# Multi-layer network mixing retention, differential attention, SSD, window and cross attention

A Trainium2 kernel in Tile, and a series of changes to it. Each change is traced through the code, then its result is given.

`Net` keeps the activations `x` in SBUF and a transposed copy split into `xh` and `xl`, so that each product with a weight is three matmuls in `mm3`. Weights are requested in advance in `asked`, loaded by DMA into `wraw` tiles, split by ScalarE and VectorE, and handed out first in, first out by `take`. The code is written out by `run`, which interleaves a main generator with lanes of smaller generators; a yielded number stands for time (a positive one moves the shared clock on, a negative one makes only its own lane wait) and a yielded function for a condition. Tile derives the semaphores from the tiles that each instruction reads and writes, and a tile's slot is reused once its last reader is done. PSUM tiles of tag `mm` share four slots, and most SBUF scratch comes from small rotating tags such as `t4`, `q2` and `rt`.

## The inputs

The reference program's inputs, by name, type and shape:

~~~text
x: float32 [1, 512, 1024]
w_in_even: float32 [1, 1024, 3584]
w_out_even: float32 [1, 1024, 1024]
w_in_odd: float32 [1, 1024, 3072]
w_out_odd: float32 [1, 1024, 1024]
lam_q1: float32 [1, 64]
lam_k1: float32 [1, 64]
lam_q2: float32 [1, 64]
lam_k2: float32 [1, 64]
subln_g: float32 [1, 128]
rel_bias: float32 [32, 8]
w_up: float32 [2, 1024, 5632]
conv_w: float32 [2, 3, 5632]
conv_b: float32 [2, 5632]
w_down: float32 [2, 2816, 1024]
ln1_g: float32 [2, 1024]
ln1_b: float32 [2, 1024]
ln2_g: float32 [2, 1024]
ln2_b: float32 [2, 1024]
mem_2: float32 [1, 256, 1024]
norm_mix_g_2: float32 [1, 1024]
w_in_2: float32 [1, 1024, 8768]
conv_w_2: float32 [1, 5, 3072]
conv_b_2: float32 [1, 3072]
dt_bias_fwd_2: float32 [1, 32]
dt_bias_bwd_2: float32 [1, 32]
a_log_fwd_2: float32 [1, 32]
a_log_bwd_2: float32 [1, 32]
d_skip_2: float32 [1, 32]
ssd_norm_g_2: float32 [1, 2048]
attn_sink_2: float32 [1, 16]
w_branch_ssd_2: float32 [1, 2048, 1024]
w_branch_attn_2: float32 [1, 1024, 1024]
w_mix_out_2: float32 [1, 1024, 1024]
norm_xattn_g_2: float32 [1, 1024]
norm_mem_g_2: float32 [1, 1024]
w_xattn_q_2: float32 [1, 1024, 1024]
w_xattn_kv_2: float32 [1, 1024, 2048]
w_xattn_out_2: float32 [1, 1024, 1024]
norm_ffn_g_2: float32 [1, 1024]
w_ffn_in_2: float32 [1, 1024, 5632]
w_ffn_out_2: float32 [1, 2816, 1024]
norm_final_g_2: float32 [1024]
~~~

## The kernel

This version passes the check below. Parts that the changes do not touch are left out, as marked.

~~~python
import math
from contextlib import ExitStack
import numpy as np
import concourse.bass as bass
import concourse.tile as tile
from concourse import mybir
from concourse._compat import with_exitstack
F32 = mybir.dt.float32
F32R = mybir.dt.float32r
AF = mybir.ActivationFunctionType
ALU = mybir.AluOpType
AX = mybir.AxisListType
PSUM = bass.MemoryType.PSUM
DRAM = bass.MemoryType.DRAM
P = 128
S = 512
NT = 4
D = 1024
DFF = 2816
KF = DFF // P
MEM = 256
NEG = -1.0e30
ALPHA = (2 * 2) ** 0.25
LN_EPS = 1e-5
RMS_EPS = 1e-6
LAM_INIT = 0.8 - 0.6 * math.exp(-0.3 * 1)
EXP_SET = "natural_log_exp_and_others"
Z0, XS0, B0, C0, DT0, Q0, KV0, GS0, GA0 = 0, 2048, 4096, 4608, 5120, 5184, 6208, 6720, 7744
PASS = 0.216
def _layout(parts):
    at, out = 0, {}
    for name, n in parts:
        out[name] = (at, n)
        at += n
    return out, at
_CL, _CN = _layout(
    [
        ("ident", P),
        ("le", P),
        ("ge", P),
        ("onehot", 640),
# ... lines 42 to 47 left out
def _t5_bucket(rel):
    n = np.maximum(rel, 0)
    nf = np.maximum(n, 1).astype(np.float32)
    large = 16 + (
        np.log(nf / np.float32(16)) / np.float32(math.log(128 / 16)) * np.float32(16)
    ).astype(np.int32)
    return np.where(n < 16, n, np.minimum(large, 31))
def _constants():
    c = np.zeros((P, _CN), np.float32)
    def put(name, a):
        at, n = _CL[name]
        c[: a.shape[0], at : at + n] = a
# ... lines 60 to 91 left out
    for b in range(2):
        src = (i // 64) * 32 + (2 * b + gi) * 8 + head
        sel[:, b] = k[:, None] == src[None]
    return c, ret.astype(np.float32).reshape(S, 2 * 2 * 4 * 64), sel.reshape(64, 2 * P)
class Net:
    def __init__(self, ctx, tc, t):
        self.tc, self.nc, self.t = tc, tc.nc, t
        nc = self.nc
        pool = lambda name, bufs, **k: ctx.enter_context(tc.tile_pool(name=name, bufs=bufs, **k))
        self.cp = pool("cp", 1)
        self.wr = pool("wr", 2)
        self.wp = pool("wp", 4)
        self.t4p = pool("t4p", 4)
        self.sm = pool("sm", 4)
        self.mmp = pool("mmp", 4, space=PSUM)
        self.n = 0
        self.c = self.cp.tile([P, _CN], F32, name="consts")
        nc.scalar.dma_start(self.c, t["consts"])
        self.ident = self.con("ident")
        self.x = self.cp.tile([P, NT, D], F32, name="x")
        self.xh = self.cp.tile([P, 8, S], F32R, name="xh")
        self.xl = self.cp.tile([P, 8, S], F32R, name="xl")
        self.lanes = []
        self.ready = 0
        self.asked, self.raws, self.split_q, self.taken = [], [], [], 0
        self.loaded = 0
    def con(self, name, parts=P):
        at, n = _CL[name]
        return self.c[:parts, at : at + n]
    def nm(self, base):
        self.n += 1
        return f"{base}_{self.n}"
    def mmt(self, shape=(P, S)):
        return self.mmp.tile(list(shape), F32, tag="mm", name=self.nm("mm"))
    def t4(self, shape=(P, D), dt=F32):
        return self.t4p.tile(list(shape), dt, tag="t4", name=self.nm("t4"))
    def small(self, n, parts=P):
        tag, bufs = ("s8", 28) if n <= 8 else ("s24", 6)
        return self.sm.tile([parts, n], F32, tag=tag, bufs=bufs, name=self.nm("sm"))
    def run(self, main):
        now, main_at, cond = 0.0, 0.0, None
        main_live = True
        while True:
            pick = None
            for lane in self.lanes:
                if not lane["q"]:
                    continue
                if lane["cond"] is not None and lane["cond"]():
                    lane["cond"] = None
                if lane["cond"] is None and lane["at"] <= now:
                    pick = lane
                    break
            if pick is None and main_live:
                if cond is not None and cond():
                    cond = None
                if cond is None and main_at <= now:
                    pick = "main"
            if pick is None:
                waits = [l["at"] for l in self.lanes if l["q"] and l["cond"] is None]
                if main_live and cond is None:
                    waits.append(main_at)
                if not waits:
                    assert not main_live and not any(l["q"] for l in self.lanes), "stuck"
                    return
                now = max(now, min(waits))
# ... lines 157 to 160 left out
            except StopIteration:
                if pick == "main":
                    main_live = False
                else:
                    pick["q"].pop(0)
# ... lines 166 to 177 left out
    def lane(self):
        lane = {"q": [], "at": 0.0, "cond": None}
        self.lanes.append(lane)
        return lane
    def ask_cols(self, w, c0, n=2):
        wide = int(P * n)
        each = min(wide, P)
        src = w[:, c0 : c0 + wide].rearrange("(k p) c -> p k c", p=P)
        cuts = [(slice(None), slice(None), slice(i, i + each)) for i in range(0, wide, each)]
        self.asked.append((src, [P, 8, wide], cuts, (8, each)))
    def ask_rows(self, w, k0, nk, c0):
        src = w[k0 * P : (k0 + nk) * P, c0 : c0 + S].rearrange("(k p) c -> p k c", p=P)
        self.asked.append((src, [P, nk, S], [(slice(None), slice(2 * i, 2 * i + 2)) for i in range(nk // 2)], (2, S)))
    def ask_toks(self, w, c0):
        self.ask_rows(w, 0, 4, c0)
        self.ask_rows(w, 4, 4, c0)
    def _load(self):
        src, shape, cuts, form = self.asked[self.loaded]
        raw = self.wr.tile(shape, F32, tag="wraw", name=self.nm("wraw"))
        self.nc.sync.dma_start(raw, src)
        self.raws.extend((raw[c], form) for c in cuts)
        self.loaded += 1
    def _split(self):
        nc = self.nc
        raw, (a, b) = self.raws.pop(0)
        hi = self.wp.tile([P, a * b], F32R, tag="whi", name=self.nm("whi"))
        lo = self.wp.tile([P, a * b], F32R, tag="wlo", name=self.nm("wlo"))
        v = lambda x: x.rearrange("p (a b) -> p a b", a=a)
        nc.scalar.activation(v(hi), raw, AF.Copy)
        nc.vector.tensor_tensor(v(lo), raw, v(hi.bitcast(F32)), ALU.subtract)
        self.split_q.append((v(hi), v(lo)))
    def take(self, n=1, ahead=2):
        while len(self.split_q) < n + ahead:
            while len(self.raws) < 4 and self.loaded < len(self.asked):
                self._load()
            if not self.raws:
                break
            self._split()
        while len(self.raws) < 3 and self.loaded < len(self.asked):
            self._load()
        out, self.split_q = self.split_q[:n], self.split_q[n:]
        assert len(out) == n
        return out
    def mm3(self, out, ah, al, bh, bl, first, last):
        mm = self.nc.tensor.matmul
        mm(out, al, bh, start=first, stop=False)
        mm(out, ah, bl, start=False, stop=False)
        mm(out, ah, bh, start=False, stop=last)
    def evac2(self, ps, hi, lo):
        self.nc.scalar.activation(hi, ps, AF.Copy)
        self.nc.vector.tensor_tensor(lo, ps, hi.bitcast(F32), ALU.subtract)
    def feat(self, piece, xs=None, cols=slice(0, S), ps=None, n=S):
        hi, lo = piece
        if xs is None:
            xs = [(self.xh[:, k], self.xl[:, k]) for k in range(8)]
        ps = self.mmt((P, n)) if ps is None else ps
        for k, (h, l) in enumerate(xs):
            self.mm3(ps[:, cols], hi[:, k], lo[:, k], h[:, cols], l[:, cols], k == 0, k == 7)
        return ps
    def feats_by_half(self, n):
        pieces = self.take(n)
        out = [self.mmt() for _ in range(n)]
        for h in range(2):
            yield lambda: self.ready >= 2 * h + 2
            for p, ps in zip(pieces, out):
                self.feat(p, cols=slice(256 * h, 256 * h + 256), ps=ps)
                yield 12 * PASS
        return out
    def toks(self, evac, nt=NT, xs=None, wait=False, hold=None):
        xh, xl = (self.xh, self.xl) if xs is None else xs
        pieces = self.take(4)
        for t in range(nt):
            if wait:
                yield lambda: self.ready >= t + 1
            if hold is not None:
                yield hold
            ps = self.mmt()
            ts = slice(t * P, (t + 1) * P)
            for k in range(8):
                hi, lo = pieces[k // 2]
                self.mm3(ps, xh[:, k, ts], xl[:, k, ts], hi[:, k % 2], lo[:, k % 2], k == 0, k == 7)
            evac(t, ps)
            yield 24 * PASS
    def bcast(self, vec):
        g = self.t4()
        self.nc.scalar.dma_start(g, vec.partition_broadcast(P))
        return g
    def rsqrt(self, out, in_, scale, eps):
        nc = self.nc
        n = in_.shape[-1]
        v = self.small(n)
        nc.vector.tensor_scalar(v, in_, scale, eps, ALU.mult, ALU.add)
        nc.gpsimd.tensor_tensor(out, v, self.con("half").to_broadcast([P, n]), ALU.pow)
    def to_feat(self, src, t, xh, xl, ps_tile):
        ts = slice(t * P, (t + 1) * P)
        for h in range(2):
            ps = ps_tile((P, 4, P))
            for k in range(4):
                c = (4 * h + k) * P
                self.nc.tensor.transpose(ps[:, k], src[:, c : c + P], self.ident)
            self.evac2(ps, xh[:, 4 * h : 4 * h + 4, ts], xl[:, 4 * h : 4 * h + 4, ts])
    def to_x(self, src, t, ps_tile):
        assert self.ready == t
        self.to_feat(src, t, self.xh, self.xl, ps_tile)
        self.ready = t + 1
    def ask_out(self, w, order):
        groups = [order[i : i + 2] for i in range(0, len(order), 2)]
        for h in range(2):
            for g in groups:
                if len(g) == 2 and g[1] == g[0] + 1:
                    self.ask_rows(w, 2 * g[0], 4, h * S)
                else:
                    for a in g:
                        self.ask_rows(w, 2 * a, 2, h * S)
    def out_proj(self, y, order, scale, norm, tail=2, conds=None):
        nc, tc = self.nc, self.tc
        self.ready = 0
        def mms(acc, t, a, piece):
            hi, lo = piece
            ts = slice(t * P, (t + 1) * P)
            for j in range(2):
                yh, yl = y[2 * a + j]
                self.mm3(
                    acc, yh[:, ts], yl[:, ts], hi[:, j], lo[:, j],
                    a == order[0] and j == 0, a == order[-1] and j == 1,
                )
        def add(acc, t, h):
            xt = self.x[:, t, h * S : (h + 1) * S]
            if scale == 1.0:
                nc.vector.tensor_tensor(xt, acc, xt, ALU.add)
            else:
                nc.vector.scalar_tensor_tensor(xt, xt, scale, acc, ALU.mult, ALU.add)
            norm.half(t, h)
        with tc.tile_pool(name=self.nm("accp"), bufs=4, space=PSUM, reuse_waits="tile") as accp:
            acct = lambda shape=(P, S): accp.tile(list(shape), F32, tag="acc", name=self.nm("acc"))
            acc = [acct() for _ in range(NT)]
            for a in order:
                if conds is not None:
                    yield conds(a)
                (p,) = self.take()
# ... lines 318 to 340 left out
    def __init__(self, net, g, b, out=None):
        self.net, self.g, self.b, self.out = net, g, b, out
        self.st = {}
        self.done = 0
    def load(self):
        self.gt, self.bt = self.net.bcast(self.g), self.net.bcast(self.b)
    def half(self, t, h):
        net = self.net
        if h == 0:
            self.st[t] = net.small(12)
        net.nc.vector.bn_stats(self.st[t][:, 6 * h : 6 * h + 6], net.x[:, t, h * S : (h + 1) * S])
# ... lines 352 to 368 left out
    def __init__(self, net, g, out=None, first=None):
        self.net, self.g, self.out, self.first = net, g, out, first
        self.st = {}
        self.done = 0
    def load(self):
        if self.first is not None:
            self.first.load()
        self.gt = self.net.bcast(self.g)
    def half(self, t, h):
        net = self.net
        if self.first is not None:
            self.first.half(t, h)
            return
        if h == 0:
            self.st[t] = net.small(2)
        junk = net.t4((P, S))
        net.nc.scalar.activation(junk, net.x[:, t, h * S : (h + 1) * S], AF.Square, accum_out=self.st[t][:, h : h + 1])
# ... lines 386 to 414 left out
    def __init__(self, net, out):
        self.net, self.out, self.done = net, out, 0
    def load(self):
        pass
    def half(self, t, h):
        pass
    def finish(self, t, ps_tile):
        self.net.nc.sync.dma_start(self.out[0, t * P : (t + 1) * P], self.net.x[:, t])
        self.done += 1
        yield 0.0
def load_cols(net, pool, name, dram, n, reps):
    nc = net.nc
    out = pool.tile([P, reps, n], F32, name=name)
    rows = net.t4((n, reps, P))
    nc.scalar.dma_start(rows, dram.rearrange("r (f p) -> f r p", p=P))
    ps = net.mmt((P, reps, n))
    for r in range(reps):
        nc.tensor.transpose(ps[:, r], rows[:, r], net.ident[:n, :n])
    nc.vector.tensor_copy(out, ps)
    return out
def ask_even(net):
    w_in, w_out = net.t["w_in_even"][0], net.t["w_out_even"][0]
    net.ask_toks(w_in, 3 * S)
    net.ask_toks(w_in, 6 * S)
    for half in range(2):
        net.ask_cols(w_in, 4 * S + half * 256)
        net.ask_cols(w_in, 5 * S + half * 256)
        net.ask_toks(w_in, half * S)
    net.ask_toks(w_in, 2 * S)
    net.ask_out(w_out, [2, 3, 0, 1])
def even_mixer(net, norm):
    nc, tc = net.nc, net.tc
    with ExitStack() as es:
        pool = es.enter_context(tc.tile_pool(name="even", bufs=1, reuse_waits="tile"))
        b8 = lambda name, shape, dt=F32: pool.tile(list(shape), dt, tag="b8", bufs=8, name=name)
        q2 = lambda base, dt=F32: pool.tile([P, S], dt, tag="q2", bufs=12, name=net.nm(base))
        with tc.tile_pool(name="ebig", bufs=2, space=PSUM, reuse_waits="tile") as bigp:
            lanes = [net.lane(), net.lane()]
            left = {"stick": 16, "ret": 4}
            rg = b8("rg", (P, NT, S))
            yield from net.toks(lambda i, ps: nc.scalar.activation(rg[:, i], ps, AF.Silu), wait=True)
            ysh, ysl = b8("ysh", (P, 4, S), F32R), b8("ysl", (P, 4, S), F32R)
            tc.keep_in_program_order(nc.scalar.preload_act_table_set(EXP_SET))
# ... lines 458 to 483 left out
def stick(net, bigp, q2, sq, sk, sv, hp, qb, yh, yl, left):
# ... lines 485 to 487 left out
    z = bigp.tile([P, 2, S], F32, tag="big", name=net.nm("z"))[:, :, :n]
# ... lines 489 to 527 left out
class Retention:
    def __init__(self, net, b8, q2, rg):
        self.net, self.b8, self.q2, self.g = net, b8, q2, rg
        self.tab = net.t["ret_tab"].rearrange("(n p) (a b c) -> n p a b c", p=P, a=2, b=2)
        self.qkT = {}
    def evac_qk(self, a):
        net, nc = self.net, self.net.nc
        dst = self.qkT[a] = self.b8(f"r{a}T", (P, 4, S))
        lane = net.lane()
        def evac(i, ps):
            tab = self.q2("rtab").rearrange("p (a b) -> p a b", a=2)
            nc.scalar.dma_start(tab, self.tab[i, :, a])
# ... lines 540 to 551 left out
        def flip(i, ra):
            yield -8.0
            tp = net.mmt((P, 4, P))
            for h in range(4):
                nc.tensor.transpose(tp[:, h], ra[:, h].rearrange("p r d -> p (r d)"), net.ident)
            nc.scalar.activation(dst[:, :, i * P : (i + 1) * P], tp, AF.Copy)
            yield 0.44
            if i == NT - 1:
                net.lanes.remove(lane)
        return evac
    def head(self, h, left):
# ... lines 563 to 565 left out
        for b in range(NT):
# ... lines 567 to 569 left out
            ps = net.mmt()
            nc.tensor.matmul(ps[:, :n], kT[:, h, b * P : (b + 1) * P], qT[:, h, b * P :], start=True, stop=True)
            nc.vector.tensor_tensor(s[:, :P], ps[:, :P], net.con("le"), ALU.mult)
            if n > P:
# ... lines 574 to 604 left out
def ask_odd(net):
    w_in, w_out = net.t["w_in_odd"][0], net.t["w_out_odd"][0]
    for hp in range(4):
        if hp % 2 == 0:
            net.ask_toks(w_in, 2 * D + hp * 256)
        net.ask_cols(w_in, hp * 256)
        net.ask_cols(w_in, D + hp * 256)
    net.ask_out(w_out, [0, 1, 2, 3])
def odd_mixer(net, norm):
    nc, tc, t = net.nc, net.tc, net.t
    with ExitStack() as es:
        pool = es.enter_context(tc.tile_pool(name="odd", bufs=1, reuse_waits="tile"))
        q2 = lambda base, dt=F32: pool.tile([P, S], dt, tag="q2", bufs=18, name=net.nm(base))
        one = lambda name, shape: pool.tile(list(shape), F32, name=name)
        with tc.tile_pool(name="obig", bufs=2, space=PSUM, reuse_waits="tile") as bigp:
            bias = rel_table(net, es, pool, bigp)
            neglam, gain = lam_and_gain(net, one)
            yh = pool.tile([P, 8, S], F32R, name="oyh")
            yl = pool.tile([P, 8, S], F32R, name="oyl")
            lanes = [net.lane(), net.lane()]
            done = set()
            for hp in range(4):
                yield lambda: len(done) >= 2 * hp - 2
                if hp % 2 == 0:
                    v = [q2("ov") for _ in range(NT)]
                    yield from net.toks(lambda i, ps: nc.scalar.activation(v[i], ps, AF.Copy), wait=hp == 0)
                    if hp == 0:
                        tc.keep_in_program_order(nc.scalar.preload_act_table_set(EXP_SET))
                qk = []
                for sc in (0.125, 1.0):
                    for _ in range(2):
                        ps = net.feat(net.take()[0])
                        a = q2("oqk")
                        nc.scalar.activation(a, ps, AF.Copy, scale=sc)
                        qk.append(a)
                        yield 24 * PASS
# ... lines 641 to 643 left out
            y = [(yh[:, k], yl[:, k]) for k in range(8)]
            yield lambda: len(done) == 8
        yield from net.out_proj(
            y, [0, 1, 2, 3], ALPHA, norm, conds=lambda a: lambda: 2 * a in done and 2 * a + 1 in done
        )
        for l in lanes:
            net.lanes.remove(l)
def rel_table(net, es, pool, bigp):
    nc, tc = net.nc, net.tc
    dp = es.enter_context(tc.tile_pool(name="odram", bufs=1, space=DRAM))
    aug = pool.tile([33, 8], F32, name="rel_aug")
    nc.vector.memset(aug, 1.0)
    nc.scalar.dma_start(aug[:32], net.t["rel_bias"])
    ps = bigp.tile([P, 2, S], F32, tag="big", name="rel_ps")
    oh = net.con("onehot", 33)
    nc.tensor.matmul(ps[:8, 0], aug, oh[:, :S], start=True, stop=True)
    nc.tensor.matmul(ps[:8, 1, :P], aug, oh[:, S:], start=True, stop=True)
    row = net.t4((8, 640))
    nc.vector.tensor_copy(row[:, :S], ps[:8, 0])
    nc.vector.tensor_copy(row[:, S:], ps[:8, 1, :P])
    scratch = dp.tile([8, P, 641], F32, name="rel_rows")
    nc.scalar.dma_start(scratch[:, :, :640], row.unsqueeze(1).to_broadcast([8, P, 640]))
    out = pool.tile([P, 8, S], F32, name="rel_tab")
    src = scratch[:, :, :]
    src = bass.AP(tensor=src.tensor, offset=src.offset + 127, ap=[[640, P], [P * 641, 8], [1, S]])
    nc.scalar.dma_start(out, src)
    return out
def lam_and_gain(net, one):
    nc, t = net.nc, net.t
    v = one("lam_v", (P, 4, 64))
    for i, n in enumerate(("lam_q1", "lam_k1", "lam_q2", "lam_k2")):
        nc.scalar.dma_start(v[:, i], t[n][0].partition_broadcast(P))
    pr = one("lam_p", (P, 2, 64))
    nc.vector.tensor_tensor(pr, v[:, 0::2], v[:, 1::2], ALU.mult)
    e = one("lam_e", (P, 2))
    nc.vector.tensor_reduce(e, pr, AX.X, ALU.add)
    nc.scalar.activation(e, e, AF.Exp)
    lam = one("lam", (P, 1))
    nc.vector.tensor_tensor(lam, e[:, 1:2], e[:, 0:1], ALU.subtract)
    nc.vector.tensor_scalar(lam, lam, -LAM_INIT, None, ALU.add)
    gain = one("sub_gain", (P, 1))
    nc.scalar.dma_start(gain, t["subln_g"][0].rearrange("(p o) -> p o", o=1))
    nc.vector.tensor_scalar(gain, gain, 1.0 - LAM_INIT, None, ALU.mult)
    return lam, gain
def diff_head(net, bigp, q2, h, sq, sk, v, bias, neglam, gain, yh, yl, done):
    nc = net.nc
    y = q2("oy").rearrange("p (i d) -> p i d", i=NT)
    ss = net.small(4)
    hv = slice((h % 4) * P, (h % 4 + 1) * P)
    for qb in range(NT):
        n = (qb + 1) * P
        qs = slice(qb * P, n)
        z = bigp.tile([P, 2, S], F32, tag="big", name=net.nm("z"))[:, :, :n]
        for i in range(2):
            r = slice(64 * i, 64 * i + 64)
            nc.tensor.matmul(z[:, i], sq[r, qs], sk[r, :n], start=True, stop=True)
        e = net.t4((P, 2, S))[:, :, :n]
        m = net.small(2)
        for i in range(2):
            nc.vector.tensor_tensor_reduce(
                out=e[:, i], in0=z[:, i], in1=bias[:, h, S - n :], scale=1.0, scalar=NEG,
                op0=ALU.add, op1=ALU.max, accum_out=m[:, i : i + 1],
            )
        nm = net.small(2)
# ... lines 708 to 710 left out
        l = net.small(2)
        for i in range(2):
            nc.scalar.activation(e[:, i], e[:, i], AF.Exp, bias=nm[:, i : i + 1], accum_out=l[:, i : i + 1])
        rl = net.small(2)
        nc.vector.reciprocal(rl, l)
        c = net.small(1)
        nc.vector.scalar_tensor_tensor(c, l[:, 0:1], neglam, rl[:, 1:2], ALU.mult, ALU.mult)
        nc.vector.scalar_tensor_tensor(e[:, 0], e[:, 1], c, e[:, 0], ALU.mult, ALU.add)
        yield -(1.6 + n * 0.003)
        tp = net.mmt((P, NT, P))
        for b in range(qb + 1):
            nc.tensor.transpose(tp[:, b], e[:, 0, b * P : (b + 1) * P], net.ident)
        w = net.t4((P, NT, P))
        if qb % 2:
            nc.vector.tensor_copy(w[:, : qb + 1], tp[:, : qb + 1])
        else:
            nc.scalar.activation(w[:, : qb + 1], tp[:, : qb + 1], AF.Copy)
        yield (qb + 1) * 0.11
        yield -(0.5 + n * 0.001)
        o = net.mmt((P, P))
        for b in range(qb + 1):
            nc.tensor.matmul(o, w[:, b], v[b][:, hv], start=b == 0, stop=b == qb)
        nc.scalar.activation(y[:, qb], o, AF.Square, scale=rl[:, 0:1], accum_out=ss[:, qb : qb + 1])
        nc.scalar.activation(y[:, qb], o, AF.Copy, scale=rl[:, 0:1])
        yield (qb + 1) * 0.22
    r = net.small(4)
    net.rsqrt(r, ss, 1.0 / P, LN_EPS)
    nc.vector.tensor_tensor(y, y, r.unsqueeze(2).to_broadcast([P, NT, P]), ALU.mult)
    yield -3.5
    tp = net.mmt((P, NT, P))
    for i in range(NT):
        nc.tensor.transpose(tp[:, i], y[:, i], net.ident)
    tp = tp.rearrange("p i d -> p (i d)")
    nc.scalar.activation(yh[:, h], tp, AF.Copy, scale=gain)
    nc.vector.scalar_tensor_tensor(yl[:, h], tp, gain, yh[:, h].bitcast(F32), ALU.mult, ALU.subtract)
    done.add(h)
    yield 0.44
def ask_hybrid(net):
    w = net.t["w_in_2"][0]
    br = net.t["w_branch_ssd_2"][0]
    net.ask_toks(w, Z0)
    net.ask_cols(w, DT0, 0.5)
    for g in range(4):
        net.ask_cols(w, B0 + g * P, 1)
        net.ask_cols(w, C0 + g * P, 1)
        for i in range(2):
            net.ask_cols(w, XS0 + g * S + i * 256)
        if g:
            ask_branch(net, br, g - 1)
            net.ask_toks(w, Z0 + g * S)
    ask_branch(net, br, 3)
    net.ask_toks(w, KV0)
    net.ask_toks(w, Q0)
    net.ask_toks(w, Q0 + S)
    for c0 in (GS0, GA0):
        for i in range(4):
            net.ask_cols(w, c0 + i * 256)
    for i in range(4):
        net.ask_cols(net.t["w_branch_attn_2"][0], i * 256)
def ask_branch(net, br, g):
    for c in range(2):
        net.ask_rows(br, 4 * g, 4, c * S)
def hybrid_mixer(net):
    nc, tc = net.nc, net.tc
    with ExitStack() as es:
        dp = es.enter_context(tc.tile_pool(name="hdram", bufs=1, space=DRAM))
        spill = dp.tile([S, D], F32, name="x_spill")
        bigp = es.enter_context(tc.tile_pool(name="hbig", bufs=2, space=PSUM, reuse_waits="tile"))
        acc = net.x.rearrange("p a (b c) -> p (a b) c", c=S)
        kv = {}
        with tc.tile_pool(name="ssd", bufs=1, reuse_waits="tile") as pool:
            yield from Ssd(net, pool, bigp, acc, spill).main()
        with tc.tile_pool(name="swa", bufs=1, reuse_waits="tile") as pool:
            yield from window_attention(net, pool, bigp, acc)
        for i in range(NT):
            nc.scalar.dma_start(net.x[:, i], spill[i * P : (i + 1) * P])
class Ssd:
    def __init__(self, net, pool, bigp, acc, spill):
        self.net, self.pool, self.bigp, self.acc, self.spill = net, pool, bigp, acc, spill
        self.xt, self.B, self.C, self.y, self.done, self.pairs = {}, {}, {}, {}, set(), {}
    def q2(self, base, dt=F32):
        return self.pool.tile([P, S], dt, tag="q2", bufs=28, name=self.net.nm(base))
    def main(self):
        net, nc, pool, t = self.net, self.net.nc, self.pool, self.net.t
        self.lanes = [net.lane(), net.lane(), net.lane()]
        self.zs = pool.tile([P, NT, S], F32, tag="z", bufs=1, name="z0")
        self.setup()
        yield from net.toks(self.evac_z, wait=True)
        for i in range(NT):
            nc.scalar.dma_start(self.spill[i * P : (i + 1) * P], net.x[:, i])
# ... lines 801 to 807 left out
        for g in range(4):
            yield from self.xbc(g)
            self.spawn(g)
            if g:
                yield lambda: g - 1 in self.done
                yield from self.branch(g - 1)
                self.zs = pool.tile([P, NT, S], F32, tag="z", bufs=1, name=f"z{g}")
                self.zready = -1
                yield from net.toks(self.evac_z)
            self.zready = g
        yield lambda: 3 in self.done
        yield from self.branch(3)
        for l in self.lanes:
            net.lanes.remove(l)
    def setup(self):
        net, nc, pool, t = self.net, self.net.nc, self.pool, self.net.t
        one = lambda name, shape, dt=F32: pool.tile(list(shape), dt, name=name)
# ... lines 825 to 846 left out
    def evac_z(self, i, ps):
        net, nc = self.net, self.net.nc
        z = self.zs[:, i]
        nc.scalar.activation(z, ps, AF.Tanh, scale=0.5)
        nc.vector.scalar_tensor_tensor(z, z, 1.0, ps, ALU.add, ALU.mult)
    def decays(self, ps):
# ... lines 853 to 931 left out
    def conv(self, ps, f):
        nc = self.net.nc
        a = self.q2("xc")
        nc.scalar.activation(a, ps, AF.Identity, bias=self.cb[:, 0, f : f + 1], scale=self.cw[:, 2, f : f + 1])
        for tap in (0, 1, 3, 4):
            o = tap - 2
            dst, src = (slice(-o, S), slice(0, S + o)) if o < 0 else (slice(0, S - o), slice(o, S))
            nc.vector.scalar_tensor_tensor(a[:, dst], ps[:, src], self.cw[:, tap, f : f + 1], a[:, dst], ALU.mult, ALU.add)
        th = self.q2("xth")
        nc.scalar.activation(th, a, AF.Tanh)
        nc.vector.scalar_tensor_tensor(a, th, 1.0, a, ALU.add, ALU.mult)
        return a
    def xbc(self, g):
# ... lines 945 to 957 left out
        yield lambda: len(self.xt[g]) == 4 and g in self.pairs
    def flip(self, g, xs):
        net, nc = self.net, self.net.nc
        yield -5.0
        xt = self.q2("xt").rearrange("p (c f) -> p c f", c=NT)
        tp = net.mmt((P, NT, P))
        for c in range(NT):
            nc.tensor.transpose(tp[:, c], xs[:, c * P : (c + 1) * P], net.ident)
        nc.scalar.activation(xt, tp, AF.Copy)
        self.xt[g].append(xt)
        yield 0.44
    def keys(self, g):
        net, nc = self.net, self.net.nc
        yield -5.0
        B, C = self.B[g], self.C[g]
# ... lines 973 to 984 left out
    def spawn(self, g):
        left = {"n": 4}
        for j in range(4):
            self.lanes[j % 2]["q"].append(self.pair(g, j, left))
        self.lanes[1]["q"].append(self.finish(g, left))
    def pair(self, g, j, left):
# ... lines 991 to 995 left out
        big = lambda n: bigp.tile([P, 2, S], F32, tag="big", name=net.nm(n))
# ... lines 997 to 1011 left out
        E = []
# ... lines 1013 to 1040 left out
        for d, order in ((0, (0, 1, 2)), (1, (2, 1, 0))):
            first = order[0]
            nc.vector.tensor_copy(sf[d][:, first], s4[:, d, first])
            for prev, c in zip(order, order[1:]):
                ch = c + d
                dec = self.dec[:, ch, at(d) : at(d) + 2].unsqueeze(2).to_broadcast([P, 2, 64])
                nc.vector.tensor_tensor(sf[d][:, c], sf[d][:, prev], dec, ALU.mult)
                nc.vector.tensor_tensor(sf[d][:, c], sf[d][:, c], s4[:, d, c], ALU.add)
# ... lines 1049 to 1064 left out
        for d, cs in ((0, slice(1, 4)), (1, slice(0, 3))):
            v = xw[d][:, 0:3]
            e = self.etok[:, cs, at(d) : at(d) + 2].unsqueeze(3).to_broadcast([P, 3, 2, 64])
            nc.vector.tensor_tensor(v, yo[:, d, 0:3].rearrange("p c (h d) -> p c h d", h=2), e, ALU.mult)
            nc.gpsimd.tensor_tensor(u[:, cs], u[:, cs], v, ALU.add)
# ... lines 1070 to 1073 left out
    def finish(self, g, left):
        net, nc = self.net, self.net.nc
        yield lambda: left["n"] == 0
        zs = self.zs
        ss = net.small(4)
        junk = net.t4((P, 2, S))
        for c in range(NT):
            nc.scalar.activation(junk[:, c % 2], zs[:, c], AF.Square, accum_out=ss[:, c : c + 1])
        r = net.small(4)
        net.rsqrt(r, ss, 1.0 / S, 4.0 * RMS_EPS)
        for c in range(NT):
            nc.vector.tensor_scalar(zs[:, c], zs[:, c], r[:, c : c + 1], None, ALU.mult)
        yield -6.0
        self.y[g] = []
        for k in range(4):
# ... lines 1089 to 1091 left out
            yh, yl = (self.pool.tile([P, S], F32R, tag="yT", bufs=8, name=net.nm("yT")) for _ in range(2))
            tp = tp.rearrange("p c f -> p (c f)")
            gain = self.ng[:, 0, 4 * g + k : 4 * g + k + 1]
            nc.scalar.activation(yh, tp, AF.Copy, scale=gain)
            nc.vector.scalar_tensor_tensor(yl, tp, gain, yh.bitcast(F32), ALU.mult, ALU.subtract)
            self.y[g].append((yh, yl))
# ... lines 1098 to 1115 left out
def window_attention(net, pool, bigp, acc):
    nc, tc, t = net.nc, net.tc, net.t
    b8 = lambda name, shape, dt=F32: pool.tile(list(shape), dt, tag="b8", bufs=7, name=name)
    one = lambda name, shape: pool.tile(list(shape), F32, name=name)
    lanes = [net.lane(), net.lane()]
    flips = net.lane()
    sink = one("sink", (P, 16))
    nc.scalar.dma_start(sink, t["attn_sink_2"][0].partition_broadcast(P))
    mask = one("band", (P, 3, P))
    nc.vector.memset(mask[:, 1], 0.0)
    nc.vector.tensor_scalar(mask[:, 0], net.con("le"), -1.0, -NEG, ALU.add, ALU.mult)
    nc.vector.tensor_scalar(mask[:, 2], net.con("ge"), -1.0, -NEG, ALU.add, ALU.mult)
    rope = net.con("rope").rearrange("p (t a d) -> p t a d", t=NT, a=2)
    kT = b8("kT", (P, 4, S))
    v = one("wv", (P, NT, 256))
    count = {"flip": 0, "item": 0}
    few = lambda: len(flips["q"]) < 2
    def turn(src, n, i, dst):
        pv = src.rearrange("p (h r d) -> p h r d", h=n, r=2)
        cs = [rope[:, i, a].unsqueeze(1).unsqueeze(1).to_broadcast([P, n, 2, 32]) for a in range(2)]
        rab = pool.tile([P, 2, n, 2, 32], F32, tag="rt", bufs=3, name=net.nm("rt"))
        ra, rb = rab[:, 0], rab[:, 1]
        nc.vector.tensor_tensor(ra, pv, cs[0], ALU.mult)
        nc.vector.tensor_tensor(rb, pv[:, :, ::-1], cs[1], ALU.mult)
        for o in dst(ra):
            nc.gpsimd.tensor_tensor(o[:, :, 0], ra[:, :, 0], rb[:, :, 0], ALU.subtract)
            nc.gpsimd.tensor_tensor(o[:, :, 1], ra[:, :, 1], rb[:, :, 1], ALU.add)
        return ra
    def flip(src, i, dst, scale):
        yield -5.0
        tp = net.mmt((P, 4, P))
        for k in range(4):
            nc.tensor.transpose(tp[:, k], src[:, k * P : (k + 1) * P], net.ident)
        nc.scalar.activation(dst[:, :, i * P : (i + 1) * P], tp, AF.Copy, scale=scale)
        count["flip"] += 1
        yield 0.44
    def evac_kv(i, ps):
        nc.scalar.activation(v[:, i], ps[:, 256:], AF.Copy)
        dup = net.t4((P, 4, 2, 2, 32))
        turn(ps[:, :256], 4, i, lambda ra: [dup[:, :, a] for a in range(2)])
        flips["q"].append(flip(dup.rearrange("p h a r d -> p (h a r d)"), i, kT, 1.0))
    def evac_q(qT):
        def evac(i, ps):
            ra = turn(ps, 8, i, lambda ra: [ra])
            flips["q"].append(flip(ra.rearrange("p h r d -> p (h r d)"), i, qT, 0.125))
        return evac
    yield from net.toks(evac_kv, hold=few)
    y = {}
    for half in range(2):
        qT = b8(f"qT{half}", (P, 4, S))
        yield from net.toks(evac_q(qT), hold=few)
        want = 4 * half + 8
        for kv in (2 * half, 2 * half + 1):
            y[kv] = b8(f"wy{kv}", (P, 2, 2, S), F32R)
            for qb in range(NT):
                lanes[qb % 2]["q"].append(
                    window_item(net, pool, bigp, qT[:, 2 * (kv % 2) : 2 * (kv % 2) + 2], kT, v, mask, sink, kv, qb, y[kv], count, want)
                )
    th_a = [None, None]
    for i in range(16):
        if i in (8, 12):
            if i == 12:
                yield lambda: count["item"] == 16
# ... lines 1179 to 1183 left out
        if i < 8:
            th = net.t4((P, S))
            nc.scalar.activation(th, ps, AF.Tanh, scale=0.5)
            nc.vector.scalar_tensor_tensor(acc[:, i], th, 1.0, acc[:, i], ALU.add, ALU.mult)
        else:
            nc.scalar.activation(th_a[(i - 8) // 4][:, i % 4], ps, AF.Tanh, scale=0.5)
    xs = [(y[f // 2][:, 0, f % 2], y[f // 2][:, 1, f % 2]) for f in range(8)]
    for f in range(8):
        ps = net.feat(net.take()[0], xs)
        yield 24 * PASS
        m = net.t4((P, S))
        nc.vector.scalar_tensor_tensor(m, th_a[f // 4][:, f % 4], 1.0, ps, ALU.add, ALU.mult)
        nc.vector.tensor_tensor(m, m, acc[:, f], ALU.add)
        nc.scalar.activation(net.xh[:, f], m, AF.Copy, scale=0.5)
        nc.vector.scalar_tensor_tensor(net.xl[:, f], m, 0.5, net.xh[:, f].bitcast(F32), ALU.mult, ALU.subtract)
    for l in lanes + [flips]:
        net.lanes.remove(l)
def window_item(net, pool, bigp, qT, kT, v, mask, sink, kv, qb, y, count, want):
# ... lines 1202 to 1211 left out
    for a in range(2):
        z = bigp.tile([P, 2, S], F32, tag="big", name=net.nm("z"))[:, :, :n]
        s = net.t4((P, 2, S))[:, :, :n]
        for i in range(2):
            r = slice(64 * i, 64 * i + 64)
            nc.tensor.matmul(z[:, i], qT[r, a, qs], kT[r, kv, lo * P : (hi + 1) * P], start=True, stop=True)
            nc.vector.tensor_tensor_reduce(
                out=s[:, i], in0=z[:, i], in1=mask[:, off : off + nb].rearrange("p b q -> p (b q)"), scale=1.0, scalar=NEG,
                op0=ALU.add, op1=ALU.max, accum_out=m[:, 2 * a + i : 2 * a + i + 1],
            )
        sc.append(s)
# ... lines 1223 to 1230 left out
    for i in range(4):
        nc.scalar.activation(sc[i // 2][:, i % 2], sc[i // 2][:, i % 2], AF.Exp, bias=nm[:, i : i + 1], accum_out=l[:, i : i + 1])
    nc.scalar.activation(es, es, AF.Exp)
    nc.vector.tensor_tensor(l, l, es, ALU.add)
    rl = net.small(4)
    nc.vector.reciprocal(rl, l)
    for i in range(4):
        nc.vector.tensor_scalar(sc[i // 2][:, i % 2], sc[i // 2][:, i % 2], rl[:, i : i + 1], None, ALU.mult)
    yield -4.5
    pT = []
    for b in range(nb):
# ... lines 1242 to 1244 left out
        p = pool.tile([P, S], F32, tag="pT", bufs=6, name=net.nm("pT"))
# ... lines 1246 to 1262 left out
def ask_cross(net):
    q = lambda n: net.t[n + "_2"][0]
    net.ask_out(q("w_mix_out"), [0, 1, 2, 3])
    for i in range(4):
        net.ask_cols(q("w_xattn_kv"), i * 256)
    for i in range(4):
        net.ask_cols(q("w_xattn_q"), i * 256)
    for i in range(2):
        net.ask_toks(q("w_xattn_kv"), D + i * S)
    net.ask_out(q("w_xattn_out"), [0, 1, 2, 3])
def cross_attention(net, norm0, norm1):
    nc, tc, t = net.nc, net.tc, net.t
    with tc.tile_pool(name="cross", bufs=1, reuse_waits="tile") as pool:
        one = lambda name, shape, dt=F32: pool.tile(list(shape), dt, name=name)
# ... lines 1277 to 1292 left out
        for hp in range(2):
            qx = [pool.tile([P, S], F32, tag="qx", bufs=8, name=net.nm("qx")) for _ in range(4)]
# ... lines 1295 to 1330 left out
def cross_item(net, pool, hp, qb, qx, kx, pT, count):
# ... lines 1332 to 1340 left out
    s = pool.tile([P, 2, MEM], F32, tag="xs", bufs=3, name=net.nm("xs"))
# ... lines 1342 to 1358 left out
def ask_ffn(net, w_up, w_down):
    for f0 in range(0, KF, 2):
        net.ask_cols(w_up, f0 * P)
        net.ask_cols(w_up, DFF + f0 * P)
    net.ask_out(w_down, list(range(KF // 2)))
def ffn(net, name, conv, gate_first, norm):
    nc, tc = net.nc, net.tc
    scale = ALPHA if conv is not None else 1.0
    with tc.tile_pool(name=name, bufs=1, reuse_waits="tile") as pool:
# ... lines 1368 to 1370 left out
        gh = pool.tile([P, KF, S], F32R, name=f"gh{name}")
        gl = pool.tile([P, KF, S], F32R, name=f"gl{name}")
# ... lines 1373 to 1408 left out
def network(ctx: ExitStack, tc: tile.TileContext, t, out, stop=99):
# ... lines 1410 to 1412 left out
    def start():
        for i in range(NT):
            nc.scalar.dma_start(net.x[:, i], t["x"][0, i * P : (i + 1) * P])
        for i in range(NT):
            net.to_x(net.x[:, i], i, net.mmt)
            yield 0.9
    def ln(n, layer, last):
        return LayerNorm(net, t[f"ln{n}_g"][layer], t[f"ln{n}_b"][layer], out if last else None)
    conv = lambda l: (t["conv_w"][l], t["conv_b"][l : l + 1])
# ... lines 1422 to 1446 left out
    def main():
        net.lane()["q"].append(start())
        for _, phase in phases:
            yield from phase()
    net.run(main())
_INS = [
# ... lines 1453 to 1459 left out
def build(inputs, **kw):
# ... lines 1461 to 1464 left out
    t = {
        n[3:-5]: nc.dram_tensor(n, a.shape, mybir.dt.from_np(a.dtype), kind="ExternalInput").ap()
        for n, a in arrays.items()
    }
    out = nc.dram_tensor("out_0_dram", (1, S, D), F32, kind="ExternalOutput").ap()
# ... lines 1470 to 1472 left out
def kernel(**inputs):
    from concourse.bass_utils import run_bass_kernel_spmd as _run
    nc, arrays = build(inputs)
    r = _run(nc, [arrays], core_ids=[0])
    return r.results[0]["out_0_dram"]
~~~

## The check

Each version is built for the chip and then run in the instruction-level simulator with its race detector on. The run must end, and the outputs must be finite and agree with the reference within bounds. A version can fail by a data race (a PSUM bank conflict among them), a semaphore race, a deadlock, NaN or inf, wrong values, a read of memory that it has not written, or a refusal by the build. The simulator fills memory that was never written with NaN and refuses most reads of bytes that still belong to an earlier tile. Tile gives a tile its slot at its first write; tiles of one tag take their slots in the order in which the code first writes them, while other ready work may be reordered; a deadlock over slots is found when the kernel is built.

## Change 1, to the kernel above

~~~diff
--- before.py
+++ after.py
@@ -1133,7 +1133,7 @@
     def turn(src, n, i, dst):
         pv = src.rearrange("p (h r d) -> p h r d", h=n, r=2)
         cs = [rope[:, i, a].unsqueeze(1).unsqueeze(1).to_broadcast([P, n, 2, 32]) for a in range(2)]
-        rab = pool.tile([P, 2, n, 2, 32], F32, tag="rt", bufs=3, name=net.nm("rt"))
+        rab = pool.tile([P, 2, n, 2, 32], F32, tag="rt", bufs=2, name=net.nm("rt"))
         ra, rb = rab[:, 0], rab[:, 1]
         nc.vector.tensor_tensor(ra, pv, cs[0], ALU.mult)
         nc.vector.tensor_tensor(rb, pv[:, :, ::-1], cs[1], ALU.mult)
~~~

The change lowers the slots of tag `rt`, from which `turn` takes its `rab` tile, from three to two. Two things are to be checked: whether `few` lets at most one `flip` that still has to read an `rt` tile stay queued when the next `rab` is first written, and whether `evac_kv`'s `rab` tiles are freed without waiting on a queued `flip`.

`few` is `lambda: len(flips["q"]) < 2`, and `run` pops an entry only on `StopIteration`, after `flip` has issued its four transposes and its copy. In `toks` nothing yields between `yield hold` and `evac(t, ps)`, so when `turn` first writes the next `rab`, at most one entry is queued. In the `evac_q` passes `dst` returns `[ra]`, so `flip` reads the `rab` tile itself. At most one older tile is unread then: it takes one slot and the new tile the other. Every `evac_q` tile before it has its last reader, a transpose, earlier in the code than the new pass's `ps`, so its slot comes free without the new tile.

In the `evac_kv` pass `dst` returns two views of `dup`, a `t4` tile. The four `nc.gpsimd.tensor_tensor` instructions inside `turn` are the last readers of `ra` and `rb`, and `flip` reads only `dup`. Each of these `rab` tiles is freed by work issued in the same call of `turn`, whatever stays queued. Two slots cover both kinds of pass.

Verdict: it passes the check.

Result: the version passed the check.

## Change 2, on top of change 1

~~~diff
--- before.py
+++ after.py
@@ -243,14 +243,12 @@
                 self.feat(p, cols=slice(256 * h, 256 * h + 256), ps=ps)
                 yield 12 * PASS
         return out
-    def toks(self, evac, nt=NT, xs=None, wait=False, hold=None):
+    def toks(self, evac, nt=NT, xs=None, wait=False):
         xh, xl = (self.xh, self.xl) if xs is None else xs
         pieces = self.take(4)
         for t in range(nt):
             if wait:
                 yield lambda: self.ready >= t + 1
-            if hold is not None:
-                yield hold
             ps = self.mmt()
             ts = slice(t * P, (t + 1) * P)
             for k in range(8):
@@ -661,11 +659,11 @@
     row = net.t4((8, 640))
     nc.vector.tensor_copy(row[:, :S], ps[:8, 0])
     nc.vector.tensor_copy(row[:, S:], ps[:8, 1, :P])
-    scratch = dp.tile([8, P, 641], F32, name="rel_rows")
-    nc.scalar.dma_start(scratch[:, :, :640], row.unsqueeze(1).to_broadcast([8, P, 640]))
+    scratch = dp.tile([8, 640], F32, name="rel_rows")
+    nc.scalar.dma_start(scratch, row)
     out = pool.tile([P, 8, S], F32, name="rel_tab")
-    src = scratch[:, :, :]
-    src = bass.AP(tensor=src.tensor, offset=src.offset + 127, ap=[[640, P], [P * 641, 8], [1, S]])
+    src = scratch[:, :]
+    src = bass.AP(tensor=src.tensor, offset=src.offset + 127, ap=[[-1, P], [640, 8], [1, S]])
     nc.scalar.dma_start(out, src)
     return out
 def lam_and_gain(net, one):
@@ -758,9 +756,9 @@
         if g:
             ask_branch(net, br, g - 1)
             net.ask_toks(w, Z0 + g * S)
-    ask_branch(net, br, 3)
     net.ask_toks(w, KV0)
     net.ask_toks(w, Q0)
+    ask_branch(net, br, 3)
     net.ask_toks(w, Q0 + S)
     for c0 in (GS0, GA0):
         for i in range(4):
@@ -1129,7 +1127,6 @@
     kT = b8("kT", (P, 4, S))
     v = one("wv", (P, NT, 256))
     count = {"flip": 0, "item": 0}
-    few = lambda: len(flips["q"]) < 2
     def turn(src, n, i, dst):
         pv = src.rearrange("p (h r d) -> p h r d", h=n, r=2)
         cs = [rope[:, i, a].unsqueeze(1).unsqueeze(1).to_broadcast([P, n, 2, 32]) for a in range(2)]
@@ -1142,7 +1139,7 @@
             nc.gpsimd.tensor_tensor(o[:, :, 1], ra[:, :, 1], rb[:, :, 1], ALU.add)
         return ra
     def flip(src, i, dst, scale):
-        yield -5.0
+        yield -7.0
         tp = net.mmt((P, 4, P))
         for k in range(4):
             nc.tensor.transpose(tp[:, k], src[:, k * P : (k + 1) * P], net.ident)
@@ -1159,11 +1156,11 @@
             ra = turn(ps, 8, i, lambda ra: [ra])
             flips["q"].append(flip(ra.rearrange("p h r d -> p (h r d)"), i, qT, 0.125))
         return evac
-    yield from net.toks(evac_kv, hold=few)
+    yield from net.toks(evac_kv)
     y = {}
     for half in range(2):
         qT = b8(f"qT{half}", (P, 4, S))
-        yield from net.toks(evac_q(qT), hold=few)
+        yield from net.toks(evac_q(qT))
         want = 4 * half + 8
         for kv in (2 * half, 2 * half + 1):
             y[kv] = b8(f"wy{kv}", (P, 2, 2, S), F32R)
~~~

The change drops `hold` and `few`, lengthens `flip`'s delay, shrinks `rel_rows` to one row per head read with partition step -1, and asks for branch 3's weights after `Q0`. Two things are to be checked: whether two `rt` slots suffice for `rab` tiles awaiting `flip`, and whether the order of `net.asked` matches the order in which `branch(3)` and `window_attention` call `take`.

Each token pass ends in `yield 24 * PASS`, 5.184, and nothing holds the next one back. The `flips` lane runs one `flip` at a time, each starting with `yield -7.0`. That wait outlasts one pass but not two, so two passes go out per `flip`: the first follows pass 3, the fifth pass 11. Passes 1 to 4 are `evac_kv`, whose `flip` reads `dup`; from pass 5 on, `flip` reads the `rab` itself. Passes 5 and 6 hold both `rt` slots, and pass 7 needs a third. The first to be freed waits for the fifth `flip`, whose `tp` is an `mm` tile. The four `mm` slots, filled in code order, hold `ps` of passes 7 to 10, each unread until `turn` gets a `rab`. Pass 11's `ps` and that `tp` get none. The circle is closed at build time.

The second place is broken too: `branch(3)` is called before `window_attention`, yet `KV0`'s pieces now come first in `net.asked`. That spoils values only in a run, which the build does not reach.

Verdict: it deadlocks.

Result: the version deadlocked.

~~~text
DeadlockException: Deadlock detected!
Tile rt_2123_13305 (needed by I-13306, InstTensorTensor from kernel.py::1135) is waiting for a slot of tag 'rt' of pool 'swa' (bufs=2); all of that tag's slots are held by rt_2118_13239, rt_2121_13275.
Tile whi_2132_13359 (needed by I-13361, InstActivation from kernel.py::206) is waiting for a slot of tag 'whi' of pool 'wp' (bufs=4); all of that tag's slots are held by whi_2112_13204, whi_2115_13210, whi_2127_13349, whi_2130_13355.
Tile wraw_2134_13363 (needed by I-13364, InstDMACopy from kernel.py::197) is waiting for a slot of tag 'wraw' of pool 'wr' (bufs=2); all of that tag's slots are held by wraw_2114_13208, wraw_2129_13353.
[cut]
~~~

## Change 3, to the kernel above

~~~diff
--- before.py
+++ after.py
@@ -243,14 +243,12 @@
                 self.feat(p, cols=slice(256 * h, 256 * h + 256), ps=ps)
                 yield 12 * PASS
         return out
-    def toks(self, evac, nt=NT, xs=None, wait=False, hold=None):
+    def toks(self, evac, nt=NT, xs=None, wait=False):
         xh, xl = (self.xh, self.xl) if xs is None else xs
         pieces = self.take(4)
         for t in range(nt):
             if wait:
                 yield lambda: self.ready >= t + 1
-            if hold is not None:
-                yield hold
             ps = self.mmt()
             ts = slice(t * P, (t + 1) * P)
             for k in range(8):
@@ -661,11 +659,11 @@
     row = net.t4((8, 640))
     nc.vector.tensor_copy(row[:, :S], ps[:8, 0])
     nc.vector.tensor_copy(row[:, S:], ps[:8, 1, :P])
-    scratch = dp.tile([8, P, 641], F32, name="rel_rows")
-    nc.scalar.dma_start(scratch[:, :, :640], row.unsqueeze(1).to_broadcast([8, P, 640]))
+    scratch = dp.tile([8, 640], F32, name="rel_rows")
+    nc.scalar.dma_start(scratch, row)
     out = pool.tile([P, 8, S], F32, name="rel_tab")
-    src = scratch[:, :, :]
-    src = bass.AP(tensor=src.tensor, offset=src.offset + 127, ap=[[640, P], [P * 641, 8], [1, S]])
+    src = scratch[:, :]
+    src = bass.AP(tensor=src.tensor, offset=src.offset + 127, ap=[[-1, P], [640, 8], [1, S]])
     nc.scalar.dma_start(out, src)
     return out
 def lam_and_gain(net, one):
@@ -758,9 +756,9 @@
         if g:
             ask_branch(net, br, g - 1)
             net.ask_toks(w, Z0 + g * S)
-    ask_branch(net, br, 3)
     net.ask_toks(w, KV0)
     net.ask_toks(w, Q0)
+    ask_branch(net, br, 3)
     net.ask_toks(w, Q0 + S)
     for c0 in (GS0, GA0):
         for i in range(4):
@@ -1142,7 +1140,7 @@
             nc.gpsimd.tensor_tensor(o[:, :, 1], ra[:, :, 1], rb[:, :, 1], ALU.add)
         return ra
     def flip(src, i, dst, scale):
-        yield -5.0
+        yield -7.0
         tp = net.mmt((P, 4, P))
         for k in range(4):
             nc.tensor.transpose(tp[:, k], src[:, k * P : (k + 1) * P], net.ident)
@@ -1159,11 +1157,11 @@
             ra = turn(ps, 8, i, lambda ra: [ra])
             flips["q"].append(flip(ra.rearrange("p h r d -> p (h r d)"), i, qT, 0.125))
         return evac
-    yield from net.toks(evac_kv, hold=few)
+    yield from net.toks(evac_kv)
     y = {}
     for half in range(2):
         qT = b8(f"qT{half}", (P, 4, S))
-        yield from net.toks(evac_q(qT), hold=few)
+        yield from net.toks(evac_q(qT))
         want = 4 * half + 8
         for kv in (2 * half, 2 * half + 1):
             y[kv] = b8(f"wy{kv}", (P, 2, 2, S), F32R)
~~~

The change removes `hold` from `toks`, lengthens `flip`'s delay, stores `rel_rows` once per head and reads it with partition step -1, and moves branch 3's weight request behind `Q0`. Two things are to be checked: whether each `take` in `branch(3)` and `window_attention` receives the piece asked for it, and whether three `rt` slots cover the `rab` tiles that unheld `flip` entries still read.

`take` hands out pieces in the order of `net.asked`. `Ssd.main` runs `yield from self.branch(3)` before `window_attention` begins, but `KV0`'s four pieces now stand first. `branch(3)` gets those, the `evac_kv` pass gets `Q0`'s, and the first `evac_q` pass gets the branch rows. All have form `(2, S)`, so nothing refuses them. This fault spoils values only when the kernel runs; the build comes earlier.

Each pass ends in `yield 24 * PASS`, 5.184, with no hold, and each `flip` starts with `yield -7.0` in a lane that runs one at a time. The wait outlasts one pass but not two, so the first `flip` follows pass 3 and the fifth pass 11. Passes 1 to 4 are `evac_kv`; from pass 5 on, `flip` reads the `rab`. Passes 5, 6 and 7 hold the three `rt` slots, and pass 8 needs a fourth, which waits for the fifth `flip`. Its `tp` needs an `mm` slot, but all four hold `ps` of passes 8 to 11, unread until `turn` gets a `rab`. Each side waits for the other.

Verdict: it deadlocks.

Result: the version deadlocked.

~~~text
DeadlockException: Deadlock detected!
Tile rt_2126_13341 (needed by I-13342, InstTensorTensor from kernel.py::1136) is waiting for a slot of tag 'rt' of pool 'swa' (bufs=3); all of that tag's slots are held by rt_2118_13239, rt_2121_13275, rt_2123_13305.
Tile whi_2132_13359 (needed by I-13361, InstActivation from kernel.py::206) is waiting for a slot of tag 'whi' of pool 'wp' (bufs=4); all of that tag's slots are held by whi_2112_13204, whi_2115_13210, whi_2127_13349, whi_2130_13355.
Tile wraw_2134_13363 (needed by I-13364, InstDMACopy from kernel.py::197) is waiting for a slot of tag 'wraw' of pool 'wr' (bufs=2); all of that tag's slots are held by wraw_2114_13208, wraw_2129_13353.
[cut]
~~~

## Change 4, to the kernel above

~~~diff
--- before.py
+++ after.py
@@ -1159,11 +1159,11 @@
             ra = turn(ps, 8, i, lambda ra: [ra])
             flips["q"].append(flip(ra.rearrange("p h r d -> p (h r d)"), i, qT, 0.125))
         return evac
-    yield from net.toks(evac_kv, hold=few)
+    yield from net.toks(evac_kv)
     y = {}
     for half in range(2):
         qT = b8(f"qT{half}", (P, 4, S))
-        yield from net.toks(evac_q(qT), hold=few)
+        yield from net.toks(evac_q(qT))
         want = 4 * half + 8
         for kv in (2 * half, 2 * half + 1):
             y[kv] = b8(f"wy{kv}", (P, 2, 2, S), F32R)
~~~

The change stops passing `hold=few` to the two `net.toks` calls in `window_attention`, so token passes no longer wait on the length of `flips["q"]`. Two things are to be checked: whether the four `t4` slots cover the `dup` tiles that queued `flip` entries still read, and whether the three `rt` slots cover the `rab` tiles from `evac_q` that await their transposes.

A token pass ends in `yield 24 * PASS`, 5.184, while `flip` starts with `yield -5.0`, and `run` looks at the lanes before `main`. The wait of `flip` n, begun before pass n + 1, is over when that pass ends. Its transposes are issued before pass n + 2 issues anything, and only then does the wait of `flip` n + 1 begin. In the `evac_kv` pass, when the `dup` of pass n + 2 is first written, only the `dup` of pass n + 1 is still unread. That makes two of the four `t4` slots.

In `evac_q` the `flip` reads `ra`, half of the `rab` tile, and the same spacing runs through all eight passes; window items in the other lanes only move the clock on. When `turn` writes the `rab` of pass n + 2, that of pass n + 1 awaits its `flip`, and that of pass n has its transposes earlier in the code. Two of three `rt` slots are needed, and an older slot comes free without the new tile. In `evac_kv` the `rab` ends with the `nc.gpsimd.tensor_tensor` work in `turn`.

Verdict: it passes the check.

Result: the version passed the check.

## Change 5, on top of change 1

~~~diff
--- before.py
+++ after.py
@@ -758,9 +758,9 @@
         if g:
             ask_branch(net, br, g - 1)
             net.ask_toks(w, Z0 + g * S)
-    ask_branch(net, br, 3)
     net.ask_toks(w, KV0)
     net.ask_toks(w, Q0)
+    ask_branch(net, br, 3)
     net.ask_toks(w, Q0 + S)
     for c0 in (GS0, GA0):
         for i in range(4):
@@ -1159,7 +1159,7 @@
             ra = turn(ps, 8, i, lambda ra: [ra])
             flips["q"].append(flip(ra.rearrange("p h r d -> p (h r d)"), i, qT, 0.125))
         return evac
-    yield from net.toks(evac_kv, hold=few)
+    yield from net.toks(evac_kv)
     y = {}
     for half in range(2):
         qT = b8(f"qT{half}", (P, 4, S))
~~~

The change asks for branch 3's weights after those at `KV0` and `Q0`, and stops passing `hold=few` to the `evac_kv` pass. Two things are to be checked: whether the four `t4` slots cover every `dup` tile that a queued `flip` has yet to read, and whether the order of `net.asked` matches the order in which `branch(3)` and `window_attention` take pieces.

`evac_kv` writes one `dup` per pass, and a pass ends in `yield 24 * PASS`, 5.184. `flip` starts with `yield -5.0`, and `run` looks at the lanes before `main`, so each `flip` issues its transposes after the pass that follows its own. When a new `dup` is written, at most the one before it is unread: two of the four `t4` slots. The `rab` tiles of this pass end inside `turn`, and the `evac_q` passes keep `hold=few`. This place holds.

`take` returns `self.split_q[:n]`, strictly in the order of `net.asked`. `Ssd.main` calls `self.branch(3)` before `window_attention` starts, while `ask_branch(net, br, 3)` now comes after `KV0` and `Q0`. Each of the three requests makes four pieces of form `(2, S)`, so shapes and counts fit and the assertion in `take` is met. `branch(3)` multiplies by the `KV0` columns, `evac_kv` builds keys and values from the `Q0` columns, and the first `evac_q` pass uses rows 1536 to 2047 of the branch weights as query weights. The `Q0 + S` pieces line up again, but three products have wrong operands.

Verdict: it gives wrong values.

Result: the version gave wrong values.

~~~text
output 0 (1, 512, 1024): relative error 1.312e+00 (under 2e-2 is asked for); farthest at (0, 88, 760): -31.98284149169922 for 19.15522575378418
~~~
